# A change to a kernel

A Trainium2 kernel in raw Bass. Each change is traced through the code before it is run; then its result is given, and at the end why.

## The inputs

From the reference program:

~~~python
D_MODEL = 1024
BATCH = 1
SEQ = 512
DEPTH = 1
DEC_BATCH = 8
DEC_SEQ = 8
PAST_LEN = 4096
PAGE_SIZE = 128
HG_HEADS = 8
HG_DK = D_MODEL // HG_HEADS
HG_DV = HG_DK
HG_WIDTH = HG_HEADS * HG_DK
HG_CHUNK = 32
NSA_HEADS = 16
NSA_HD = D_MODEL // NSA_HEADS
NSA_KV_HEADS = 4
NSA_GROUP = NSA_HEADS // NSA_KV_HEADS
NSA_WIDTH = NSA_HEADS * NSA_HD
KV_WIDTH = NSA_KV_HEADS * NSA_HD
N_NSA_BRANCH = 3
CMP_BLOCK = 32
SEL_BLOCK = 64
SEL_TOPK = 8
WINDOW = 512
Q_BLOCK = 128
SEL_Q_BLOCK = 64
FORCE_BONUS = 1.0e4
ATT_SCALE = NSA_HD ** -0.5
N_BRANCH = 2
D_FF = 2816
CONV_W = 3
EPS = 1e-6
NEG = -1e30
IN_SPLITS = (HG_WIDTH,) * 4 + (NSA_WIDTH,) + (KV_WIDTH,) * 6 + (NSA_HEADS * N_NSA_BRANCH, N_BRANCH * D_MODEL)
IN_COLS = sum(IN_SPLITS)
IN_OFFSETS = [int(o) for o in np.cumsum(IN_SPLITS)[:-1]]
kernel_name = 'hybrid_hgrn2_nsa_convffn_step'
_drawn_inputs = setup_inputs
def setup_inputs(seed: int = 0) -> dict:
    key = jax.random.key(seed)
    ks = jax.random.split(key, 24)
    f32 = jnp.float32
    n_pages = PAST_LEN // PAGE_SIZE
    n_used = DEC_BATCH * n_pages
    n_pool = (5 * n_used + 3) // 4
    wb = min(WINDOW, PAST_LEN)
    nrm = lambda k, shape, s: jax.random.normal(k, shape, f32) * s
    page_table = jax.random.permutation(ks[0], n_pool)[:n_used].reshape(DEC_BATCH, n_pages).astype(jnp.int32)
    return {
        'x_prompt': nrm(ks[1], (BATCH, SEQ, D_MODEL), 1.0),
        'x_sample': nrm(ks[2], (DEC_BATCH, DEC_SEQ, D_MODEL), 1.0),
        'cache_cmp_kv': nrm(ks[3], (DEPTH, n_pool, PAGE_SIZE, 2, NSA_KV_HEADS, NSA_HD), 1.0),
        'cache_sel_kv': nrm(ks[4], (DEPTH, n_pool, PAGE_SIZE, 2, NSA_KV_HEADS, NSA_HD), 1.0),
        'page_table': page_table,
        'state_win_kv': nrm(ks[5], (DEPTH, DEC_BATCH, wb, 2, NSA_KV_HEADS, NSA_HD), 1.0),
        'state_hgrn': nrm(ks[6], (DEPTH, DEC_BATCH, HG_HEADS, HG_DK, HG_DV), 0.5),
        'state_conv': nrm(ks[7], (DEPTH, DEC_BATCH, CONV_W - 1, 2 * D_FF), 1.0),
        'w_in': nrm(ks[8], (DEPTH, D_MODEL, IN_COLS), D_MODEL ** -0.5),
        'hg_lb_logits': nrm(ks[9], (DEPTH + 1, HG_WIDTH), 0.1),
        'hg_norm_g': 1.0 + nrm(ks[10], (DEPTH, HG_DV), 0.05),
        'w_out': nrm(ks[11], (DEPTH, D_MODEL, D_MODEL), D_MODEL ** -0.5),
        'w_up': nrm(ks[12], (DEPTH, D_MODEL, 2 * D_FF), D_MODEL ** -0.5),
        'conv_w': nrm(ks[13], (DEPTH, CONV_W, 2 * D_FF), 0.5),
        'conv_b': nrm(ks[14], (DEPTH, 2 * D_FF), 0.01),
        'w_down': nrm(ks[15], (DEPTH, D_FF, D_MODEL), D_FF ** -0.5),
        'g_pre_mix': 1.0 + nrm(ks[16], (DEPTH, D_MODEL), 0.05),
        'g_post_mix': 1.0 + nrm(ks[17], (DEPTH, D_MODEL), 0.05),
        'g_pre_ffn': 1.0 + nrm(ks[18], (DEPTH, D_MODEL), 0.05),
        'g_post_ffn': 1.0 + nrm(ks[19], (DEPTH, D_MODEL), 0.05),
    }
def setup_inputs(seed=0):
    import zlib
    import numpy as np
    out = dict(_drawn_inputs(seed))
    spreads = {}
    factors = {'conv_b': 6.082}
    for name, (base, spread) in spreads.items():
        noise = np.random.default_rng([zlib.crc32(name.encode()), seed]).standard_normal(out[name].shape)
        drawn = base * np.exp(spread * noise) if base else spread * noise
        out[name] = __import__('jax').numpy.asarray(drawn.astype(out[name].dtype))
    for name, factor in factors.items():
        out[name] = (out[name] * factor).astype(out[name].dtype)
    return out
~~~

## The kernel

This version passes the check below. Parts that the changes do not touch are left out, as marked.

~~~python
import numpy as np
import concourse.bass as bass
from concourse import mybir
from contextlib import ExitStack
F32 = mybir.dt.float32
BF16 = mybir.dt.bfloat16
U32 = mybir.dt.uint32
I32 = mybir.dt.int32
ALU = mybir.AluOpType
ACT = mybir.ActivationFunctionType
AX = mybir.AxisListType
P = 128
D = 1024
T = 512
SB = 8
ST = 8
S = SB * ST
N = T + S
NHF = N // 2
KD = D // P
PT = T // P
TT = PT + 1
TR = [P] * PT + [S]
HH = 8
CH = 32
NCH = T // CH
CPT = P // CH
NH, G, R, HD = 16, 4, 4, 64
KV = G * HD
BR = 3
CB = 32
PB = T // CB
NPG = 32
SELB = 64
NSB = NPG * P // SELB
WIN = 512
FF = 2816
NF = FF // P
EPS = 1e-6
NEG = -1.0e30
BONUS = 1.0e4
SCALE = HD ** -0.5
WB = 256
O_HQ, O_HF, O_HI, O_HG, O_NQ, O_KV = 0, D, 2 * D, 3 * D, 4 * D, 5 * D
O_NG = O_KV + 6 * KV
O_MG = O_NG + NH * BR
C_KS, C_VS, C_KW, C_VW = 2 * KV, 3 * KV, 4 * KV, 5 * KV
NSLOT = 4
U_KV = 4 * HH
U_KT = U_KV + 18
U_CM = U_KT + 4
U_NQ = U_CM + 1
U_NG = U_NQ + 8
U_MG = U_NG + 1
U_UP = U_MG + 16
B_KV = 4 * HH
B_NQ = B_KV + 6
B_NG = B_NQ + 4
B_MG = B_NG + 1
B_WO = B_MG + 8
B_UP = B_WO + 4
B_DN = B_UP + NF
DN_T = [(0, 4), (4, 4), (8, 4), (12, 4), (16, 4), (20, 2)]
PGC = 4
NPC = NPG // PGC
NC = NPC + 2
LAG = NC + 6
K_POOL = (0, 1, 2)
KAHEAD, VAHEAD = 4, 3
NKR, NVR = 6, 5
def wait(eng, semaphore, value):
    if value > 0:
        eng.wait_ge(semaphore, value)
def build(nc, x_p, x_s, cache_c, cache_s, ptab, win_kv, st_hg, st_cv, w_in, lb_lg, hg_g, w_out, w_up,
# ... lines 75 to 77 left out
    with ctx:
        def sb(name, shape, dt=F32):
            return ctx.enter_context(nc.sbuf_tensor(name, shape, dt))
        def sem(name):
            return ctx.enter_context(nc.semaphore(name))
# ... lines 83 to 116 left out
        q8f = sb("q8f", [P, 1])
        pidx = sb("pidx", [P, SB, 8], U32)
        gate = sb("gate", [P, TT, NH * BR])
        gateq = sb("gateq", [P, SB, BR])
# ... lines 121 to 127 left out
        M = 48892
        mem = sb("mem", [P, M])
        at = [0]
        def view(n, start=None):
            a = at[0] if start is None else start
            at[0] = a + n
            assert at[0] <= M, (at[0], M)
            return mem[:, a:a + n]
        hT = view(KD * N).rearrange("p (k n) -> p k n", n=N)
        a_ohg = at[0]
        ohg = view(KD * N).rearrange("p (k n) -> p k n", n=N)
        wring = view(NSLOT * KD * WB)
        wslot = [wring[:, s * KD * WB:(s + 1) * KD * WB] for s in range(NSLOT)]
        cmt = view(SB * 2 * KV).rearrange("p (b c) -> p b c", c=2 * KV)
        a_kvt = at[0]
        kvt = view(TT * 6 * KV).rearrange("p (i c) -> p i c", c=6 * KV)
        a_r = at[0]
        CROW = 4 * 2 * KV
        cring = [view(CROW, a_kvt + i * CROW) for i in range(3)]
        cpart = view(2 * KV)
        at[0] = a_r
        qb, gb, eb, rb, fb, xb = [[view(N) for _ in range(2)] for _ in range(6)]
        vt = [view(TT * P).rearrange("p (i c) -> p i c", c=P) for _ in range(2)]
        vm = [view(CPT * P).rearrange("p (c v) -> p c v", v=P) for _ in range(PT)]
        vms = view(SB * P).rearrange("p (b v) -> p b v", v=P)
        att = view(T).rearrange("p (i t) -> p i t", t=P)
        att_s = view(S)
        ktok = view(T).rearrange("p (i t) -> p i t", t=P)
        ktok_s = view(P)
        dec = [view(NCH + SB) for _ in range(2)]
        st = view((NCH + 1) * P).rearrange("p (c v) -> p c v", v=P)
        s0s = [view(SB * P).rearrange("p (b v) -> p b v", v=P) for _ in range(2)]
        s1s = view(SB * P).rearrange("p (b v) -> p b v", v=P)
        at[0] = a_r
        xt = [view(D) for _ in range(2)]
        xn = [view(D) for _ in range(2)]
        junk = view(D)
        crow = view(4 * P).rearrange("p (a c) -> p a c", c=P)
        ptb, ptc = view(SB * NPG).bitcast(I32), view(SB * NPG)
        at[0] = a_r
        onsa = view(KD * N).rearrange("p (k n) -> p k n", n=N)
        kT = view(4 * N).rearrange("p (b g n) -> p b g n", b=2, g=2)
        kcz = view(4 * PB).rearrange("p (g e c) -> p g e c", g=2, e=2)
        qbd = view(SB * 2 * S).rearrange("p (b g q) -> p b g q", b=SB, g=2)
        a_vcz = at[0]
        vcz = view(G * R * HD).rearrange("p (g r d) -> p g r d", g=G, r=R)
        a_d = at[0]
        nqT = view(KD * N).rearrange("p (k n) -> p k n", n=N)
        pr = [view(T) for _ in range(4)]
# ... lines 177 to 179 left out
        pcT = [view(T).rearrange("p (g t) -> p g t", t=P) for _ in range(2)]
        at[0] = a_d
        SELW = NPG * P + S
        SCW = SELW + WIN + S
        sc = [view(SCW), None]
        nr = NSLOT * KD * WB // (PGC * KV)
        ering = [wring[:, s * PGC * KV:(s + 1) * PGC * KV].rearrange("p (g c) -> p g c", c=KV)
                 for s in [(B_MG % NSLOT * (nr // NSLOT) + i) % nr for i in range(nr)]]
        ering += [view(PGC * KV).rearrange("p (g c) -> p g c", c=KV) for _ in range(NKR + NVR - len(ering))]
        kTs = [view(2 * PGC * P).rearrange("p (g n) -> p g n", g=2) for _ in range(2)]
        pTs = [view(PGC * P).rearrange("p (j q) -> p j q", q=P)]
# ... lines 191 to 196 left out
        at[0] = a_vcz
# ... lines 198 to 202 left out
        at[0] = a_x1
# ... lines 204 to 209 left out
        at[0] = a_r + KD * N
        mgb = [view(N) for _ in range(2)]
        junk2 = view(D)
        at[0] = a_f
        gT = view(NF * N).rearrange("p (j n) -> p j n", n=N)
        EXS = 2 + T
        EXT = EXS + SB * (ST + 2)
        ext = [[view(EXT) for _ in range(2)] for _ in range(2)]
        CVW = EXT - 2
# ... lines 219 to 221 left out
        NCO = 2 + 2 * SB
# ... lines 223 to 227 left out
        ps = ctx.enter_context(nc.psum_tensor("ps", [P, 8, 512], F32))
# ... lines 229 to 234 left out
        x_in = [sem("x_in0"), sem("x_in1")]
        rs_ok = sem("rs_ok")
        xn_ok = sem("xn_ok")
        xtr_ok = sem("xtr_ok")
        hT_ok = sem("hT_ok")
        w_in_s = [sem(f"w_in{i}") for i in range(NSLOT)]
        dnb_ok = sem("dnb_ok")
        proj = sem("proj")
        qg_ok = sem("qg_ok")
        cm_ok = sem("cm_ok")
        up_ok = sem("up_ok")
        ssum_ok = sem("ssum_ok")
        a_dn = sem("a_dn")
        v_dn = sem("v_dn")
        idx_ok = sem("idx_ok")
        cg_in = [sem(f"cg_in{i}") for i in range(3)]
        cg_used = sem("cg_used")
        ef_ok = sem("ef_ok")
        lf_ok = sem("lf_ok")
        d_ok = sem("d_ok")
        ex_ok = sem("ex_ok")
        eq_ok = sem("eq_ok")
        kq_ok = sem("kq_ok")
        vt_ok = sem("vt_ok")
        s0_in = [sem("s0_in0"), sem("s0_in1")]
        ktr_ok = sem("ktr_ok")
        ktok_ok = sem("ktok_ok")
        at_ok = sem("at_ok")
        att_ok = sem("att_ok")
        vm_ok = sem("vm_ok")
        u_ok = sem("u_ok")
# ... lines 266 to 342 left out
        gate_d = nc.dram_tensor("gate_scratch", (S, NH * BR), F32, kind="Internal").ap()
        cache_rows = cache_c.rearrange("l n (q r) h g d -> (l n q) (r h g d)", r=4)
# ... lines 345 to 352 left out
        def xrows(i):
            return xp2[i * P:(i + 1) * P, :] if i < PT else xs2
# ... lines 355 to 386 left out
        B_ALL = B_DN + 2 * len(DN_T)
# ... lines 388 to 391 left out
        def pu(u):
            return ps[:, 2 * (u % 2):2 * (u % 2) + 2, 0:NHF]
        def halves(v):
            return v.rearrange("p (a n) -> p a n", a=2)
# ... lines 396 to 415 left out
        UNITS = [(i, h + e, br) for i in range(PT) for h in range(0, NH, 2) for br in range(2) for e in range(2)]
        NU = len(UNITS)
        TLAG, VLAG = 4, 7
        NP = 5
        PIECES = [[(2 * 512 * k, 1024)] for k in range(4)] + [[(NPG * P, S), (SELW, WIN + S)]]
        def lands(ring, pages, window):
            n = []
            for kq in range(SB * (NPC + 1)):
                n.append((n[kq - ring] if kq >= ring else 0) + 16 * (pages if kq % (NPC + 1) < NPC else window))
            return n
        kland, gland = lands(NKR, PGC - len(K_POOL), 1), lands(NKR, len(K_POOL), 0)
        vland = lands(NVR, PGC, 1)
        def v_used(kq):
            bb, cc = divmod(kq - NVR, NPC + 1)
            return NC * bb + cc + 1
        NCST = 30
        WSEQ = [("wo", 0)] + [x for i in range(1, TT) for x in (("wo", i), ("tr", i - 1))] + [("tr", TT - 1)]
        def head(h):
            gp, e, r = h // 8, (h // 4) % 2, h % 4
            return gp, e, gp * 4 + r
        @block.sync
        def _(sp):
# ... lines 438 to 447 left out
            def weights(b):
                if b >= NSLOT:
                    sp.wait_ge(*block_used(b - NSLOT))
                for dst, src in wcols(b):
                    sp.dma_start(dst, src).then_inc(w_in_s[b % NSLOT], 16)
# ... lines 453 to 474 left out
            K_SP = [j for j in range(PGC) if j not in K_POOL]
# ... lines 476 to 518 left out
            sp.wait_ge(kvo_out, 16 * (5 + SB))
            sp.wait_ge(hgo_out, 32 * HH)
            sp.wait_ge(win_out, 16 * SB)
        @block.gpsimd
        def _(pool):
            g = nc.gpsimd
            done = [0]
            def c(ins):
                ins.then_inc(const, 1)
                done[0] += 1
# ... lines 529 to 532 left out
            c(g.iota(q4i[:, :], [[0, 1]], base=0, channel_multiplier=2))
            pool.wait_ge(const, done[0])
            def sel(v, pattern, base, mult, fill, op=ALU.is_ge):
                c(g.affine_select(out=v, in_=v, pattern=pattern, compare_op=op, fill=fill, base=base,
                                  channel_multiplier=mult))
# ... lines 538 to 546 left out
            sel(c16[:, 0, :], [[-1, ST]], 0, 1, NEG)
            sel(c16[:, 1, :], [[1, ST]], -1, -1, NEG)
            pool.wait_ge(const, done[0])
            sel(hmask[:, :].rearrange("p (c t) -> p c t", t=CH), [[-CH, CPT], [0, CH]], 0, 1, 0.0)
            sel(hmask_s[:, :].rearrange("p (c t) -> p c t", t=ST), [[-ST, SB], [0, ST]], 0, 1, 0.0)
            sel(cmask[:, :], [[CH, CPT]], CH - 1, -1, 0.0)
            sel(cmask_s[:, :], [[ST, SB]], ST - 1, -1, 0.0)
            assert done[0] == NCST, done[0]
            pool.wait_ge(idx_ok, 1)
            gathers = [0]
            def gather(n):
                for _ in range(n):
                    k = gathers[0]
                    if k == SB * 8:
                        return
                    wait(pool, cg_used, k - 2)
                    b, q = divmod(k, 8)
                    pool.indirect_dma_start(cring[k % 3], None, cache_rows,
                                            bass.IndirectOffsetOnAxis(pidx[:, b, q:q + 1], 0)).then_inc(cg_in[k % 3], 16)
                    gathers[0] += 1
            gather(3)
            for h in range(HH + 1):
                if h < HH:
                    wait(pool, ohg_ok, h - 1)
                    pool.dma_start(s0s[h % 2], st_hg[0, :, h, :, :].rearrange("b k v -> k b v")).then_inc(s0_in[h % 2], 16)
                if h > 0:
                    o = h - 1
                    vo = vt[o % 2]
                    pool.wait_ge(vt_ok, o + 1)
                    for i in range(PT):
                        if o:
                            pool.wait_ge(u_ok, 6 * (o - 1) + i + 1)
                        g.tensor_tensor(vm[i], vo[:, i, :].unsqueeze(1).to_broadcast([P, CPT, P]),
                                        cmask[:, :].unsqueeze(2).to_broadcast([P, CPT, P]), ALU.mult).then_inc(vm_ok, 1)
                    wait(pool, u_ok, 6 * o)
                    g.tensor_tensor(vms[0:S], vo[0:S, PT, :].unsqueeze(1).to_broadcast([S, SB, P]),
                                    cmask_s[:, :].unsqueeze(2).to_broadcast([S, SB, P]), ALU.mult).then_inc(vm_ok, 1)
                    if h < HH:
                        gather(4)
                    pool.wait_ge(st_ok, 5 * h)
                    pool.dma_start(hgo_p[0, 0, o, :, :], st[:, NCH, :]).then_inc(hgo_out, 16)
                    pool.dma_start(hgo_s[0, :, o, :, :].rearrange("b k v -> k b v"), s1s).then_inc(hgo_out, 16)
                if h < HH:
                    gather(8 - 4 * (h > 0))
            for b in range(SB):
                pool.dma_start(win_s[0, b, 0:WIN - ST].rearrange("w h g d -> w (h g d)"),
                               win_kv[0, b, ST:WIN].rearrange("w h g d -> w (h g d)")).then_inc(win_out, 16)
            def e_gather(kq):
                b, c = divmod(kq, NPC + 1)
                for j in K_POOL:
                    i = b * NPG + c * PGC + j
                    pool.indirect_dma_start(kring[kq % NKR][:, j, :], None, pool_rows,
                                            bass.IndirectOffsetOnAxis(sidx[:, i:i + 1], 0)).then_inc(pg_g[kq % NKR], 16)
            pool.wait_ge(proj, U_NG + 1)
            for kq in range(KAHEAD):
                e_gather(kq)
            for n, (i, h, br) in enumerate(UNITS):
                if n % 2:
                    continue
                pool.wait_ge(cf_ok, n + 1)
                v = pr[n % 4][:, 0:(i + 1) * P]
                g.tensor_scalar(v, v, ssm[:, n % 4:n % 4 + 1], gate[:, i, BR * h + 1 + br:BR * h + 2 + br], ALU.mult, ALU.mult)\
                    .then_inc(pn_ok[0], 1)
            pool.wait_ge(pv_ok, NU)
            pool.wait_ge(qbd_ok, 1)
            for s in range(NC * SB + LAG):
                b, c = divmod(s + KAHEAD, NC)
                if b < SB and c < NPC:
                    kq = b * (NPC + 1) + c
                    if kq >= KAHEAD:
                        wait(pool, ek_ok, kq - NKR + 1)
                        e_gather(kq)
            for j in range(NF):
                pool.wait_ge(ext_ok, j + 1)
                wait(pool, cot_ok, j - 1)
                for a in range(2):
                    e, o = ext[j % 2][a], cog[j % 2][:, a * NCO:(a + 1) * NCO]
# ... lines 624 to 628 left out
        def _(act):
            a = nc.scalar
            n_a = [0]
            def link(ins):
                ins.then_inc(a_dn, 1)
                n_a[0] += 1
                act.wait_ge(a_dn, n_a[0])
# ... lines 636 to 640 left out
            def factor(rows, ss, rs):
                link(a.activation(rs, ss, ACT.Ln, scale=1.0 / D, bias=epsc[0:rows]))
                a.activation(rs, rs, ACT.Exp, scale=-0.5).then_inc(rs_ok, 1)
# ... lines 644 to 649 left out
            def unit(u):
                act.wait_ge(proj, u + 1)
            def h_sig(h, k, buf):
                u = 4 * h + k
                unit(u)
                if k == 0:
                    wait(act, ohg_ok, h - 1)
                a.activation(halves(buf[h % 2]), pu(u), ACT.Sigmoid).then_inc(eq_ok, 1)
            def h_ef(h):
                u = 4 * h + 1
                unit(u)
                a.activation(halves(rb[h % 2]), pu(u), ACT.Sigmoid)
                a.activation(halves(eb[h % 2]), pu(u), ACT.Sigmoid, scale=-1.0).then_inc(ef_ok, 1)
            def h_lf(h):
                act.wait_ge(ef_ok, h + 1)
                a.activation(fb[h % 2], rb[h % 2], ACT.Ln, scale=oml[:, h:h + 1], bias=lb[:, h:h + 1]).then_inc(lf_ok, 1)
            def h_v(h):
                u = 4 * h + 2
                unit(u)
                b0 = 2 * (u % 2)
                a.activation(vt[h % 2][:, 0:PT, :], ps[:, b0, :].rearrange("p (i c) -> p i c", c=P), ACT.Copy)
                a.activation(vt[h % 2][0:S, PT, :], ps[0:S, b0 + 1, 0:P], ACT.Copy).then_inc(vt_ok, 1)
            def h_exps(h):
                act.wait_ge(d_ok, h + 1)
                x, f, r = xb[h % 2], fb[h % 2], rb[h % 2]
                link(a.activation(x, f, ACT.Exp))
                a.activation(f, f, ACT.Exp, scale=-1.0)
                a.activation(r, r, ACT.Exp).then_inc(ex_ok, 1)
            def h_ktok(h):
                act.wait_ge(ktr_ok, h + 1)
                a.activation(ktok, ps[:, 4, :].rearrange("p (i t) -> p i t", t=P), ACT.Copy)
                act.wait_ge(at_ok, h + 1)
                a.activation(ktok_s[0:S, :], ps[0:S, 6, 0:P], ACT.Copy).then_inc(ktok_ok, 1)
            def h_osq(h):
                act.wait_ge(o_ok, h + 1)
                a.activation(fb[h % 2][:, 0:T], ps[:, 7, :], ACT.Square)
                a.activation(fb[h % 2][:, T:N], ps[:, 6, 192:192 + S], ACT.Square).then_inc(osq_ok, 1)
            def h_rs(h):
                act.wait_ge(oss_ok, h + 1)
                act.wait_ge(kq_ok, h + 1)
                q = qb[h % 2]
                link(a.activation(halves(q), ps[:, 4:6, 0:NHF], ACT.Ln, scale=1.0 / P, bias=epsc[:, :]))
                a.activation(q, q, ACT.Exp, scale=-0.5).then_inc(ors_ok, 1)
            def kv_rows(u):
                b, k = divmod(u - U_KV, 3)
                unit(u)
                c0 = b * KV
                if k < 2:
                    ins = a.activation(kvt[:, 2 * k:2 * k + 2, c0:c0 + KV], ps[:, 2 * (u % 2):2 * (u % 2) + 2, 0:KV], ACT.Copy)
                else:
                    ins = a.activation(kvt[0:S, PT, c0:c0 + KV], ps[0:S, 2 * (u % 2), 0:KV], ACT.Copy)
                ins.then_inc(kv_ok, 1)
            for h in range(HH + 1):
                new, old = h < HH, h > 0
                if old:
                    h_sig(h - 1, 3, gb)
                if new:
                    h_sig(h, 0, qb)
                else:
                    act.wait_ge(cg_used, SB * 8)
                    kv_rows(U_KV)
                if old:
                    h_ktok(h - 1)
                if new:
                    h_ef(h)
                    h_lf(h)
                    h_v(h)
                    h_exps(h)
                else:
                    kv_rows(U_KV + 1)
                    kv_rows(U_KV + 2)
                if old:
                    h_osq(h - 1)
                if not new:
                    kv_rows(U_KV + 3)
                if old:
                    h_rs(h - 1)
            for u in range(U_KV + 4, U_KT):
                kv_rows(u)
            act.wait_ge(kv_ok, U_KT - U_KV)
            for k, (op, os) in enumerate(((cmp_p, cmp_s), (sel_p, sel_s), (win_p, None))):
                c0 = 2 * KV * k
                act.dma_start(op[0, 0].rearrange("(i p) h g d -> p i (h g d)", p=P), kvt[:, 0:PT, c0:c0 + 2 * KV]).then_inc(kvo_out, 16)
                if os is not None:
                    act.dma_start(os[0].rearrange("b t h g d -> (b t) (h g d)"), kvt[0:S, PT, c0:c0 + 2 * KV]).then_inc(kvo_out, 16)
            for b in range(SB):
                act.dma_start(win_s[0, b, WIN - ST:WIN].rearrange("w h g d -> w (h g d)"),
                              kvt[b * ST:(b + 1) * ST, PT, C_KW:C_KW + 2 * KV]).then_inc(kvo_out, 16)
            act.wait_ge(ohg_ok, HH)
            act.wait_ge(hgo_out, 32 * HH)
            for u in range(U_KT, U_CM):
                br, gp = divmod(u - U_KT, 2)
# ... lines 742 to 751 left out
            def c_exp(i):
                act.wait_ge(cms_ok, i + 1)
                a.activation(pcw, pcw, ACT.Exp).then_inc(cex_ok, 1)
            def c_evac(i):
                act.wait_ge(cpt_ok, i + 1)
                if i >= 2:
                    act.wait_ge(pv_ok, (i - 1) * NU // PT)
                a.activation(pcT[i % 2], ps[:, 7, :].rearrange("p (g t) -> p g t", t=P), ACT.Copy).then_inc(cpT_ok, 1)
# ... lines 760 to 779 left out
            def e_c2(b):
                act.wait_ge(c1_ok, b + 1)
                a.activation(kcs, cbank[:, 0:2 * P].rearrange("p (g n) -> p g n", g=2), ACT.Copy, scale=1.0 / CB).then_inc(c2_ok, 1)
            def e_c5(b):
                act.wait_ge(c4_ok, b + 1)
                a.activation(psm, cbank[:, 256:384], ACT.Exp, bias=cst2[:, 0:1], accum_out=cst2[:, 1:2]).then_inc(c5_ok, 1)
            def e_c7(b):
                act.wait_ge(c7_ok, b + 1)
                if b >= 2:
                    act.wait_ge(epv_ok, NC * (b - 2) + 1)
                a.activation(pscT[b % 2], cbank[:, 384:512], ACT.Copy).then_inc(c10_ok, 1)
            def e_exp(b, ks):
                for k in ks:
                    if k == 0:
                        act.wait_ge(enm_ok, b + 1)
                    for q, (o, n) in enumerate(PIECES[k]):
                        v = sc[b % 2][:, o:o + n]
                        ins = a.activation(v, v, ACT.Exp, bias=est[:, b % 2, 12 + (q > 0):13 + (q > 0)],
                                           accum_out=est[:, b % 2, 14 + k + (q > 0):15 + k + (q > 0)])
                if 4 in ks:
                    ins.then_inc(eex_ok, 1)
# ... lines 801 to 853 left out
            def f_out(j):
                act.wait_ge(cot_ok, j + 1)
                a.activation(cvo.rearrange("p (a c) -> p a c", a=2)[:, :, j * P:(j + 1) * P],
                             ps[0:NCO, 6 + j % 2, 0:2 * P].rearrange("p (a c) -> p a c", a=2), ACT.Copy).then_inc(cvo_ok, 1)
# ... lines 858 to 891 left out
        def _(dve):
            v = nc.vector
            n_v = [0]
            def mark(ins):
                ins.then_inc(v_dn, 1)
                n_v[0] += 1
            def link(ins):
                mark(ins)
                dve.wait_ge(v_dn, n_v[0])
# ... lines 901 to 930 left out
            dve.wait_ge(actc, 1)
            link(v.tensor_tensor(lbt[:, 0, :], lbt[:, 1, :], lbt[:, 2, :], ALU.add))
            link(v.reciprocal(lbt[:, 0, :], lbt[:, 0, :]))
            link(v.tensor_tensor(lb[:, :], lbt[:, 1, :], lbt[:, 0, :], ALU.mult))
            link(v.tensor_scalar(oml[:, :], lb[:, :], -1.0, 1.0, ALU.mult, ALU.add))
            dve.wait_ge(econst, 2)
            link(v.tensor_copy(pen8[:, :, :], ps[:, 6, 0:2 * ST].rearrange("p (a t) -> p a t", a=2)))
# ... lines 938 to 940 left out
            def norm_tile(i):
                n = TR[i]
                dve.wait_ge(rs_ok, i + 1)
                wait(dve, xtr_ok, i - 1)
                v.tensor_scalar(xn[i % 2][0:n, :], xt[i % 2][0:n, :], st_rs[0:n, 0, i:i + 1], None, ALU.mult).then_inc(xn_ok, 1)
            def tile_out(i, pairn, gcol, count):
                n = TR[i]
                dve.wait_ge(xtr_ok, count)
                src = ps[:, 2 * pairn:2 * pairn + 2, :].rearrange("p a (k n) -> p (a k) n", n=P)[:, :, 0:n]
                v.tensor_tensor(hT[:, :, i * P:i * P + n], src, par[:, gcol:gcol + 8].unsqueeze(2).to_broadcast([P, KD, n]),
                                ALU.mult).then_inc(hT_ok, 1)
            norm_tile(0)
            for i in range(TT):
                if i + 1 < TT:
                    norm_tile(i + 1)
                tile_out(i, i % 2, 0, i + 1)
            mark(v.memset(att, 0.0))
            mark(v.memset(att_s, 0.0))
            sums = [0]
            def rowsum(n):
                for _ in range(n):
                    k = sums[0]
                    if k == SB * 8:
                        return
                    b, q = divmod(k, 8)
                    dve.wait_ge(cg_in[k % 3], 16 * (k // 3 + 1))
                    out = cmt[:, b, :] if q == 0 else cpart
                    ins = v.tensor_reduce(out, cring[k % 3].rearrange("p (r c) -> p c r", r=4), AX.X, ALU.add)
                    ins.then_inc(cg_used, 1)
                    dve.wait_ge(cg_used, k + 1)
                    if q:
                        link(v.tensor_tensor(cmt[:, b, :], cmt[:, b, :], cpart, ALU.add))
                    sums[0] += 1
            def prep2(h):
                r, f = rb[h % 2], fb[h % 2]
                dve.wait_ge(lf_ok, h + 1)
                link(v.tensor_tensor_scan(r, scanm[:, :], f, 0.0, ALU.mult, ALU.add))
                for (o, m, c, t) in ((0, T, NCH, CH), (T, S, SB, ST)):
                    rv = r[:, o:o + m].rearrange("p (c t) -> p c t", t=t)
                    ins = v.tensor_tensor(f[:, o:o + m].rearrange("p (c t) -> p c t", t=t), rv,
                                          rv[:, :, t - 1:t].to_broadcast([P, c, t]), ALU.subtract)
                ins.then_inc(d_ok, 1)
            def silu(h, k, buf, count):
                u = 4 * h + k
                b = buf[h % 2]
                dve.wait_ge(eq_ok, count)
                v.tensor_tensor(halves(b), pu(u), halves(b), ALU.mult).then_inc(qg_ok, 1)
            def kq(h):
                q, e, r, f, x = qb[h % 2], eb[h % 2], rb[h % 2], fb[h % 2], xb[h % 2]
                dve.wait_ge(ex_ok, h + 1)
                dve.wait_ge(qg_ok, 2 * h + 1)
                for (o, m, t, k, n) in ((0, T, CH, 0, NCH), (T, S, ST, NCH, SB)):
                    mark(v.tensor_copy(dec[h % 2][:, k:k + n], r[:, o:o + m].rearrange("p (c t) -> p c t", t=t)[:, :, t - 1]))
                dve.wait_ge(v_dn, n_v[0])
                v.scalar_tensor_tensor(e, e, oml[:, h:h + 1], f, ALU.mult, ALU.mult)
                v.tensor_tensor(x, x, q, ALU.mult)
                v.tensor_tensor(r, r, q, ALU.mult).then_inc(kq_ok, 1)
            def masked(h):
                dve.wait_ge(at_ok, h + 1)
                v.copy_predicated(att, hmask[:, :].bitcast(U32).unsqueeze(1).to_broadcast([P, PT, P]),
                                  ps[:, 5, :].rearrange("p (i t) -> p i t", t=P))
                dve.wait_ge(ktok_ok, h + 1)
                v.copy_predicated(att_s[0:S, :], hmask_s[:, :].bitcast(U32), ps[0:S, 6, 128:128 + S]).then_inc(att_ok, 1)
            def states(h):
                d = dec[h % 2]
                wait(dve, hgo_out, 32 * h)
                for i in range(PT):
                    dve.wait_ge(u_ok, 6 * h + i + 1)
                    for c in range(CPT):
                        k = i * CPT + c
                        up = ps[:, 4 + i % 2, c * P:(c + 1) * P]
                        if k == 0:
                            ins = v.tensor_copy(st[:, 1, :], up)
                        else:
                            ins = v.scalar_tensor_tensor(st[:, k + 1, :], st[:, k, :], d[:, k:k + 1], up, ALU.mult, ALU.add)
                        if c < CPT - 1:
                            link(ins)
                    ins.then_inc(st_ok, 1)
                    dve.wait_ge(st_ok, 5 * h + i + 1)
                dve.wait_ge(s0_in[h % 2], 16 * (h // 2 + 1))
                for b in range(SB):
                    if b % 4 == 0:
                        dve.wait_ge(u_ok, 6 * h + 5 + b // 4)
                    ins = v.scalar_tensor_tensor(s1s[:, b, :], s0s[h % 2][:, b, :], d[:, NCH + b:NCH + b + 1],
                                                 ps[:, 4 + b // 4, (b % 4) * P:(b % 4 + 1) * P], ALU.mult, ALU.add)
                ins.then_inc(st_ok, 1)
            def head_out(h):
                q = qb[h % 2]
                dve.wait_ge(ors_ok, h + 1)
                dve.wait_ge(qg_ok, 2 * h + 2)
                v.scalar_tensor_tensor(q[:, 0:T], ps[:, 7, :], par[:, 32:33], q[:, 0:T], ALU.mult, ALU.mult)
                link(v.scalar_tensor_tensor(q[:, T:N], ps[:, 6, 192:192 + S], par[:, 32:33], q[:, T:N], ALU.mult, ALU.mult))
                v.tensor_tensor(ohg[:, h, :], q, gb[h % 2], ALU.mult).then_inc(ohg_ok, 1)
            for h in range(HH + 1):
                new, old = h < HH, h > 0
                if old:
                    silu(h - 1, 3, gb, 2 * h)
                if new:
                    silu(h, 0, qb, 2 * h + 1)
                if old:
                    masked(h - 1)
                if new:
                    rowsum(2)
                if old:
                    states(h - 1)
                if new:
                    prep2(h)
                    rowsum(3)
                    kq(h)
                    rowsum(3)
                if old:
                    head_out(h - 1)
            dve.wait_ge(ohg_ok, HH)
            dve.wait_ge(hgo_out, 32 * HH)
            mark(v.memset(kcz, 0.0))
            link(v.memset(vcz, 0.0))
            dve.wait_ge(proj, U_CM + 1)
            b0 = 2 * (U_CM % 2)
            for e in range(2):
                v.tensor_copy(kcz[64 * e:64 * e + 64, :, e, :], ps[64 * e:64 * e + 64, b0, 0:2 * PB].rearrange("p (g c) -> p g c", g=2))
            for r in range(R):
                ins = v.tensor_copy(vcz[CB * r:CB * r + CB, :, r, :], ps[CB * r:CB * r + CB, b0 + 1, 0:KV].rearrange("p (g d) -> p g d", g=G))
            ins.then_inc(cm_ok, 1)
            link(v.memset(qbd, 0.0))
            dve.wait_ge(nq_ok, 8)
            for gp in range(2):
                for e in range(2):
                    for r in range(R):
# ... lines 1069 to 1074 left out
            def c_scores(i):
                wait(dve, cpr_ok, i)
                dve.wait_ge(csc_ok, i + 1)
                for gp in range(2):
                    mark(v.tensor_tensor(pcw[:, 8 * gp:8 * gp + 8, :].rearrange("p (e r) c -> p e r c", e=2),
                                         ps[:, 7, gp * P:(gp + 1) * P].rearrange("p (r e c) -> p e r c", r=R, e=2),
                                         cpen[:, i:i + 1, :].unsqueeze(1).to_broadcast([P, 2, R, PB]), ALU.add))
                dve.wait_ge(v_dn, n_v[0])
                link(v.tensor_reduce(cst1[:, 0, :], pcw, AX.X, ALU.max))
                v.tensor_tensor(pcw, pcw, cst1[:, 0, :].unsqueeze(2).to_broadcast([P, NH, PB]), ALU.subtract).then_inc(cms_ok, 1)
            def c_probs(i):
                dve.wait_ge(cex_ok, i + 1)
                link(v.tensor_tensor(pcw, pcw, cm01[:, i:i + 1, :].to_broadcast([P, NH, PB]), ALU.mult))
                link(v.tensor_reduce(cst1[:, 1, :], pcw, AX.X, ALU.add))
                link(v.tensor_scalar(cst1[:, 1, :], cst1[:, 1, :], 1e-30, None, ALU.max))
                link(v.reciprocal(cst1[:, 1, :], cst1[:, 1, :]))
                link(v.tensor_tensor(cst1[:, 2, :], cst1[:, 1, :], gv[:, i, :, 0], ALU.mult))
                wait(dve, cpt_ok, i)
                v.tensor_tensor(pcm[:, :, 0:PB], pcw, cst1[:, 2, :].unsqueeze(2).to_broadcast([P, NH, PB]), ALU.mult).then_inc(cpr_ok, 1)
            def pair_out(k):
                i, hp = divmod(k, NH // 2)
                dve.wait_ge(pv_ok, 4 * (k + 1))
                v.tensor_copy(onsa[:, hp, i * P:(i + 1) * P], ps[:, 5 + k % 2, 0:P]).then_inc(on_ok, 1)
# ... lines 1098 to 1100 left out
            for n in range(NU + VLAG + 1):
                if n < NU:
                    i, h, br = UNITS[n]
                    dve.wait_ge(sc_ok, n + 1)
                    wait(dve, p_ok, n - 3)
                    v.tensor_reduce(nmx[:, n % 4:n % 4 + 1], ps[:, n % 3, 0:(i + 1) * P], AX.X, ALU.max, negate=True).then_inc(nm_ok, 1)
                m = n - 2
                if 0 <= m < NU:
# ... lines 1109 to 1123 left out
            def e_c4(b):
                dve.wait_ge(c3_ok, b + 1)
                v.tensor_reduce(cst2[:, 0:1], cbank[:, 256:384], AX.X, ALU.max, negate=True).then_inc(c4_ok, 1)
            def e_c6(b):
                dve.wait_ge(c5_ok, b + 1)
                link(v.reciprocal(cst2[:, 2:3], cst2[:, 1:2]))
                link(v.tensor_scalar(psm, psm, cst2[:, 2:3], None, ALU.mult))
                wait(dve, c7_ok, b)
                v.tensor_scalar(psg, psm, gateq[:, b, 0:1], 1.0 / CB, ALU.mult, ALU.mult)
                pv2 = psm.rearrange("p (s c) -> p s c", c=2)
                v.tensor_tensor(pair, pv2[:, :, 0], pv2[:, :, 1], ALU.add).then_inc(c6_ok, 1)
            def e_c8(b):
                q = G * ST
                dve.wait_ge(c7_ok, b + 1)
                dve.wait_ge(c10_ok, b + 1)
                wait(dve, c9_ok, b)
                v.memset(imp[0:q, NSB:NSB + 1], BONUS)
                v.tensor_copy(imp[0:q, 1:NSB], cbank[0:q, 1:NSB])
                link(v.tensor_scalar(imp[0:q, 0:1], cbank[0:q, 0:1], BONUS, None, ALU.add))
                link(v.max(out=est[0:q, 0, 24:32], in_=imp[0:q, :]))
                link(v.match_replace(out=imr[0:q, :], in_to_replace=est[0:q, 0, 24:32], in_values=imp[0:q, :], imm_value=-1.0))
                link(v.tensor_tensor(pen32[0:q, :], imr[0:q, :], imp[0:q, :], ALU.is_equal))
                v.tensor_scalar(pen32[0:q, :], pen32[0:q, :], NEG, None, ALU.mult).then_inc(c8_ok, 1)
            def e_c10(b):
                dve.wait_ge(c9_ok, b + 1)
                v.tensor_copy(penq[b % 2], cbank[:, 64:64 + NSB + 1]).then_inc(pq_ok, 1)
                dve.wait_ge(pq_ok, b + 1)
            def e_scale(b, pieces):
                for k in pieces:
                    for q, (a, n) in enumerate(PIECES[k]):
                        x = sc[b % 2][:, a:a + n]
                        ins = v.tensor_scalar(x, x, est[:, b % 2, 20 + (q > 0):21 + (q > 0)], None, ALU.mult)
                    ins.then_inc(epn_ok, 1)
            def e_out(b):
                dve.wait_ge(epv_ok, NC * (b + 1))
                for g in range(G):
                    q = R * ST
                    ins = v.tensor_copy(osb[q * g:q * g + q, b, :], obank[q * g:q * g + q, HD * (g % 2):HD * (g % 2) + HD])
                ins.then_inc(eo_ok, 1)
# ... lines 1163 to 1169 left out
            for s in range(NC * SB + LAG + 1):
# ... lines 1171 to 1175 left out
                if b < SB:
# ... lines 1177 to 1182 left out
                    if c < NPC:
                        link(v.tensor_tensor(w[:, c * 512:(c + 1) * 512].rearrange("p (s k) -> p s k", k=SELB),
                                             bank.rearrange("p (s k) -> p s k", k=SELB),
                                             penq[b % 2][:, 8 * c:8 * c + 8].unsqueeze(2).to_broadcast([P, 8, SELB]), ALU.add))
                        v.tensor_reduce(x[:, c:c + 1], w[:, c * 512:(c + 1) * 512], AX.X, ALU.max).then_inc(esc_ok, 1)
                    elif c == NPC:
                        v.tensor_tensor(w[:, SELW:SELW + ST], bank[:, 0:ST], pen8[:, 1, :], ALU.add)
                        link(v.tensor_copy(w[:, SELW + ST:SELW + WIN], bank[:, ST:WIN]))
                        v.tensor_reduce(x[:, 10:11], w[:, SELW:SELW + WIN], AX.X, ALU.max).then_inc(esc_ok, 1)
                    else:
                        mark(v.tensor_tensor(w[:, NPG * P:SELW], bank[:, 0:S], pnew[:, b, :], ALU.add))
                        link(v.tensor_tensor(w[:, SELW + WIN:SCW], bank[:, S:2 * S], pnew[:, b, :], ALU.add))
                        mark(v.tensor_reduce(x[:, 8:9], w[:, NPG * P:SELW], AX.X, ALU.max))
                        v.tensor_reduce(x[:, 11:12], w[:, SELW + WIN:SCW], AX.X, ALU.max).then_inc(esc_ok, 1)
                        dve.wait_ge(esc_ok, s + 1)
                        v.tensor_reduce(x[:, 12:13], x[:, 0:9], AX.X, ALU.max, negate=True)
                        v.tensor_reduce(x[:, 13:14], x[:, 10:12], AX.X, ALU.max, negate=True).then_inc(enm_ok, 1)
                if c == 4 and 0 < b <= SB:
                    y = est[:, (b - 1) % 2, :]
# ... lines 1202 to 1222 left out
            for u in range(U_MG, U_UP):
# ... lines 1224 to 1229 left out
                else:
# ... lines 1231 to 1233 left out
                    link(v.tensor_tensor(m, onsa[:, j, :], m, ALU.mult))
                    v.tensor_tensor(ohg[:, j, :], ohg[:, j, :], m, ALU.add).then_inc(u_hT, 1)
            dve.wait_ge(par_in, 16 * 8)
            for i in range(TT + 1):
                if i < TT:
# ... lines 1239 to 1244 left out
                    link(v.scalar_tensor_tensor(hv.rearrange("p (a c) -> p a c", a=2), ps[0:n, 2 * w:2 * w + 2, :],
                                                st_rs[0:n, 1, i:i + 1], gqm[0:n].rearrange("p (a c) -> p a c", a=2), ALU.mult, ALU.mult))
                    v.tensor_tensor(x1[0:n, i, :], hv, xr[i % 2][0:n], ALU.add).then_inc(x1_ok, 1)
                if i >= 1:
                    tile_out(i - 1, WSEQ.index(("tr", i - 1)) % 4, 8, TT + i)
                if i < TT:
                    dve.wait_ge(rs_ok, TT + 2 * i + 2)
                    v.tensor_scalar(hv, x1[0:n, i, :], st_rs[0:n, 2, i:i + 1], None, ALU.mult).then_inc(xn_ok, 1)
            for j in range(NF):
                dve.wait_ge(ext_ok, j + 1)
# ... lines 1255 to 1275 left out
            def half_sums(i):
                n = TR[i]
                dve.wait_ge(fo_ok, TT + i + 1)
                v.tensor_tensor(st_ss[0:n, 3, i:i + 1], st_ss[0:n, 3, i:i + 1], st_ss[0:n, 0, i:i + 1], ALU.add).then_inc(ssum_ok, 1)
            half_sums(0)
            for i in range(TT):
# ... lines 1282 to 1295 left out
        def _(pe):
            t = nc.tensor
            def weights(b):
                pe.wait_ge(w_in_s[b % NSLOT], landed[b])
# ... lines 1300 to 1325 left out
            def feature(u, lhs):
                banks_free(u)
                for a in range(2):
                    for k in range(KD):
                        mm = t.matmul(ps[:, 2 * (u % 2) + a, 0:NHF], lhs(k), hT[:, k, a * NHF:(a + 1) * NHF],
                                      start=(k == 0), stop=(k == KD - 1))
                mm.then_inc(proj, 1)
            def rows(u, k3, b):
                banks_free(u)
                w = wslot[b % NSLOT].rearrange("p (k c) -> p k c", c=WB)
                for a, i in enumerate(range(2 * k3, min(2 * k3 + 2, TT))):
                    n = TR[i]
                    for k in range(KD):
                        mm = t.matmul(ps[0:n, 2 * (u % 2) + a, 0:WB], hT[:, k, i * P:i * P + n], w[:, k, :],
                                      start=(k == 0), stop=(k == KD - 1))
                mm.then_inc(proj, 1)
            def wcol(b, m):
                w = wslot[b % NSLOT].rearrange("p (k c) -> p k c", c=WB)
                return lambda k: w[:, k, m * P:(m + 1) * P]
# ... lines 1345 to 1367 left out
            def transposes(i, pairn, src):
                n = TR[i]
                for k in range(KD):
                    mm = t.transpose(ps[:, 2 * pairn + k // 4, (k % 4) * P:(k % 4) * P + n], src[0:n, k * P:(k + 1) * P],
                                     ident[0:n, 0:n])
                mm.then_inc(xtr_ok, 1)
# ... lines 1374 to 1390 left out
            def h_updates(h, tiles):
                if tiles[0] == 0:
                    pe.wait_ge(ktok_ok, h + 1)
                    pe.wait_ge(att_ok, h + 1)
                for i in tiles:
                    pe.wait_ge(vm_ok, 5 * h + i + 1)
                    if i >= 2:
                        pe.wait_ge(st_ok, 5 * h + i - 1)
                    t.matmul(ps[:, 4 + i % 2, :], ktok[:, i, :], vm[i].rearrange("p c v -> p (c v)"), start=True, stop=True)\
                        .then_inc(u_ok, 1)
            def h_updates_s(h):
                pe.wait_ge(vm_ok, 5 * h + 5)
                for a in range(2):
                    pe.wait_ge(st_ok, 5 * h + 3 + a)
                    t.matmul(ps[:, 4 + a, :], ktok_s[0:S, :], vms[0:S, 4 * a:4 * a + 4, :].rearrange("p b v -> p (b v)"),
                             start=True, stop=True).then_inc(u_ok, 1)
# ... lines 1407 to 1425 left out
            def h_sums(h):
                pe.wait_ge(osq_ok, h + 1)
                pe.wait_ge(st_ok, 5 * h + 5)
                for a in range(2):
                    mm = t.matmul(ps[:, 4 + a, 0:NHF], ones[:, :], fb[h % 2][:, a * NHF:(a + 1) * NHF], start=True, stop=True)
                mm.then_inc(oss_ok, 1)
            def kv_unit(u):
                b, k = divmod(u - U_KV, 3)
                if k == 0:
                    weights(B_KV + b)
                rows(u, k, B_KV + b)
            pe.wait_ge(hT_ok, TT)
            def h_first(h):
                h_updates(h, (0, 1))
            def h_rest(h):
                if h == HH - 1:
                    h_updates(h, (2, 3))
                h_updates_s(h)
                h_out(h)
            STAGES = (h_keys, h_first, h_rest, h_sums)
# ... lines 1446 to 1489 left out
            def c_scores(i):
                if i:
                    pe.wait_ge(cpT_ok, i)
                for j in range(8):
                    gp = j // R
                    mm = t.matmul(ps[:, 7, j * 2 * PB:(j + 1) * 2 * PB], nqT[:, j, i * P:(i + 1) * P],
                                  kcz[:, gp, :, :].rearrange("p e c -> p (e c)"), start=True, stop=True)
                mm.then_inc(csc_ok, 1)
            def c_transposes(i):
                pe.wait_ge(cpr_ok, i + 1)
                for g in range(G):
                    mm = t.transpose(ps[:, 7, g * P:(g + 1) * P], pcm[:, g * R:(g + 1) * R, :].rearrange("p r c -> p (r c)"), ident[:, :])
                mm.then_inc(cpt_ok, 1)
# ... lines 1503 to 1552 left out
            def e_c1(b):
                wait(pe, pq_ok, b)
                for gp in range(2):
                    mm = t.transpose(cbank[:, gp * P:(gp + 1) * P], cmt[:, b, gp * P:(gp + 1) * P], ident[:, :])
                mm.then_inc(c1_ok, 1)
            def e_c3(b):
                pe.wait_ge(c2_ok, b + 1)
                for gp in range(2):
                    mm = t.matmul(cbank[64 * gp:64 * gp + 64, 256:384], qbd[:, b, gp, :], kcs[:, gp, :], start=True, stop=True)
                mm.then_inc(c3_ok, 1)
            def e_c7(b):
                pe.wait_ge(c6_ok, b + 1)
                t.transpose(cbank[:, 384:512], psg, ident[:, :])
                t.matmul(cbank[0:G * ST, 0:NSB], rmat[:, :], pair, start=True, stop=True).then_inc(c7_ok, 1)
            def e_c9(b):
                pe.wait_ge(c8_ok, b + 1)
                t.matmul(cbank[:, 64:64 + NSB + 1], rmatT[:, :], pen32[0:G * ST, :], start=True, stop=True).then_inc(c9_ok, 1)
# ... lines 1570 to 1661 left out
            for idx, (what, i) in enumerate(WSEQ):
                w = idx % 4
                if idx >= 4:
                    ww, j = WSEQ[idx - 4]
                    pe.wait_ge(x1_ok if ww == "wo" else hT_ok, j + 1 if ww == "wo" else TT + j + 1)
                n = TR[i]
                if what == "tr":
# ... lines 1669 to 1680 left out
            def cin(j):
                wait(pe, ext_ok, j - 1)
                for x in range(2):
                    mm = t.transpose(ps[:, 4 + j % 2, x * 2 * SB:(x + 1) * 2 * SB], cvi[:, x * FF + j * P:x * FF + (j + 1) * P],
                                     ident[0:2 * SB, 0:2 * SB])
                mm.then_inc(cin_ok, 1)
            def cot(j):
                pe.wait_ge(cog_ok, j + 1)
                wait(pe, cvo_ok, j - 1)
                for x in range(2):
                    mm = t.transpose(ps[0:NCO, 6 + j % 2, x * P:(x + 1) * P], cog[j % 2][:, x * NCO:(x + 1) * NCO], ident[:, :])
                mm.then_inc(cot_ok, 1)
# ... lines 1693 to 1733 left out
_INS = ['x_prompt', 'x_sample', 'cache_cmp_kv', 'cache_sel_kv', 'page_table', 'state_win_kv', 'state_hgrn', 'state_conv',
        'w_in', 'hg_lb_logits', 'hg_norm_g', 'w_out', 'w_up', 'conv_w', 'conv_b', 'w_down',
        'g_pre_mix', 'g_post_mix', 'g_pre_ffn', 'g_post_ffn']
_OUTS = [(1, T, D), (SB, ST, D), (1, 1, T, 2, G, HD), (1, SB, ST, 2, G, HD), (1, 1, T, 2, G, HD), (1, SB, ST, 2, G, HD),
         (1, 1, WIN, 2, G, HD), (1, SB, WIN, 2, G, HD), (1, 1, HH, P, P), (1, SB, HH, P, P), (1, 1, 2, 2 * FF), (1, SB, 2, 2 * FF)]
def kernel(**inputs):
# ... lines 1740 to 1743 left out
    for name in _INS:
        a = np.ascontiguousarray(inputs[name])
        arrays[f"in_{name}"] = a
        args.append(nc.dram_tensor(f"in_{name}", a.shape, mybir.dt.from_np(a.dtype), kind="ExternalInput").ap())
    for i, shape in enumerate(_OUTS):
        args.append(nc.dram_tensor(f"out_{i}", shape, F32, kind="ExternalOutput").ap())
# ... lines 1750 to 1753 left out
~~~

## The check

Each version is built for the chip and then run in the instruction-level simulator with its race detector on. The run must end, and the outputs must be finite and agree with the reference within bounds. A version can fail by a data race, a semaphore race, a deadlock, NaN or inf, wrong values, a read of memory that it has not written, or a refusal by the build. The simulator fills memory that was never written with NaN and refuses most reads of bytes that still belong to an earlier tile.

## Change 1, to the kernel above

~~~diff
--- before.py
+++ after.py
@@ -143,9 +143,9 @@
         kvt = view(TT * 6 * KV).rearrange("p (i c) -> p i c", c=6 * KV)
         a_r = at[0]
         CROW = 4 * 2 * KV
-        cring = [view(CROW, a_kvt + i * CROW) for i in range(3)]
-        cpart = view(2 * KV)
-        at[0] = a_r
+        cacc = [view(CROW, a_kvt + i * CROW) for i in range(4)]
+        a_h = at[0]
+        assert a_h >= a_r
         qb, gb, eb, rb, fb, xb = [[view(N) for _ in range(2)] for _ in range(6)]
         vt = [view(TT * P).rearrange("p (i c) -> p i c", c=P) for _ in range(2)]
         vm = [view(CPT * P).rearrange("p (c v) -> p c v", v=P) for _ in range(PT)]
@@ -158,7 +158,7 @@
         st = view((NCH + 1) * P).rearrange("p (c v) -> p c v", v=P)
         s0s = [view(SB * P).rearrange("p (b v) -> p b v", v=P) for _ in range(2)]
         s1s = view(SB * P).rearrange("p (b v) -> p b v", v=P)
-        at[0] = a_r
+        at[0] = a_h
         xt = [view(D) for _ in range(2)]
         xn = [view(D) for _ in range(2)]
         junk = view(D)
@@ -247,7 +247,7 @@
         a_dn = sem("a_dn")
         v_dn = sem("v_dn")
         idx_ok = sem("idx_ok")
-        cg_in = [sem(f"cg_in{i}") for i in range(3)]
+        ca_in = [sem(f"ca_in{i}") for i in range(4)]
         cg_used = sem("cg_used")
         ef_ok = sem("ef_ok")
         lf_ok = sem("lf_ok")
@@ -559,12 +559,19 @@
                     k = gathers[0]
                     if k == SB * 8:
                         return
-                    wait(pool, cg_used, k - 2)
-                    b, q = divmod(k, 8)
-                    pool.indirect_dma_start(cring[k % 3], None, cache_rows,
-                                            bass.IndirectOffsetOnAxis(pidx[:, b, q:q + 1], 0)).then_inc(cg_in[k % 3], 16)
+                    half, q, a = k // 32, k // 4 % 8, k % 4
+                    b = 4 * half + a
+                    if q == 0:
+                        wait(pool, cg_used, b - 3)
+                        pool.indirect_dma_start(cacc[a], None, cache_rows,
+                                                bass.IndirectOffsetOnAxis(pidx[:, b, q:q + 1], 0)).then_inc(ca_in[a], 16)
+                    else:
+                        pool.wait_ge(ca_in[a], 16 * (8 * half + q))
+                        pool.indirect_dma_start(cacc[a], None, cache_rows,
+                                                bass.IndirectOffsetOnAxis(pidx[:, b, q:q + 1], 0),
+                                                compute_op=ALU.add).then_inc(ca_in[a], 16)
                     gathers[0] += 1
-            gather(3)
+            gather(4)
             for h in range(HH + 1):
                 if h < HH:
                     wait(pool, ohg_ok, h - 1)
@@ -706,7 +713,7 @@
                 if new:
                     h_sig(h, 0, qb)
                 else:
-                    act.wait_ge(cg_used, SB * 8)
+                    act.wait_ge(cg_used, SB)
                     kv_rows(U_KV)
                 if old:
                     h_ktok(h - 1)
@@ -959,17 +966,11 @@
             sums = [0]
             def rowsum(n):
                 for _ in range(n):
-                    k = sums[0]
-                    if k == SB * 8:
-                        return
-                    b, q = divmod(k, 8)
-                    dve.wait_ge(cg_in[k % 3], 16 * (k // 3 + 1))
-                    out = cmt[:, b, :] if q == 0 else cpart
-                    ins = v.tensor_reduce(out, cring[k % 3].rearrange("p (r c) -> p c r", r=4), AX.X, ALU.add)
-                    ins.then_inc(cg_used, 1)
-                    dve.wait_ge(cg_used, k + 1)
-                    if q:
-                        link(v.tensor_tensor(cmt[:, b, :], cmt[:, b, :], cpart, ALU.add))
+                    b = sums[0]
+                    acc = cacc[b % 4]
+                    dve.wait_ge(ca_in[b % 4], 16 * 8 * (b // 4 + 1))
+                    link(v.tensor_tensor(acc[:, 0:4 * KV], acc[:, 0:4 * KV], acc[:, 4 * KV:8 * KV], ALU.add))
+                    v.tensor_tensor(cmt[:, b, :], acc[:, 0:2 * KV], acc[:, 2 * KV:4 * KV], ALU.add).then_inc(cg_used, 1)
                     sums[0] += 1
             def prep2(h):
                 r, f = rb[h % 2], fb[h % 2]
@@ -1037,19 +1038,18 @@
                     silu(h - 1, 3, gb, 2 * h)
                 if new:
                     silu(h, 0, qb, 2 * h + 1)
+                if h == HH:
+                    rowsum(4)
                 if old:
                     masked(h - 1)
-                if new:
-                    rowsum(2)
-                if old:
                     states(h - 1)
                 if new:
                     prep2(h)
-                    rowsum(3)
                     kq(h)
-                    rowsum(3)
                 if old:
                     head_out(h - 1)
+                if h == HH // 2 - 1:
+                    rowsum(4)
             dve.wait_ge(ohg_ok, HH)
             dve.wait_ge(hgo_out, 32 * HH)
             mark(v.memset(kcz, 0.0))
~~~

### Trace

1. Hunks in order.
 - Views: `cring` (3) and `cpart` go. `cacc`, four views of CROW from `a_kvt`, comes, with `a_h = at[0]`, and the head buffers now start there.
 - The second `at[0] = a_r` becomes `a_h`: `xt`, `xn`, `junk`, `crow`, `ptb`, `ptc`.
 - Semaphores: `cg_in[3]` becomes `ca_in[4]`.
 - Pool `gather`: new order (half, q, a), accumulating DMAs, and a first call of 4.
 - ACT: waits on `cg_used` for SB instead of SB * 8.
 - DVE `rowsum`: two adds per sample into `cmt`, with `cg_used` counted per sample.
 - DVE head loop: rowsum(2/3/3) replaced by rowsum(4) at h = 8 (before `masked`) and at the end of h = 3.

2. Layout. `kvt` is 5*1536 = 7680 words and CROW is 2048, so `cacc` covers `a_kvt` to `a_kvt+8192`, which is 512 words past `a_r`. With hT 4608, ohg 4608, wring 8192, cmt 4096 and kvt 7680, a_r = 29184 and a_h = 29696. Head buffers: 6912 + 1280 + 2048 + 1024 + 512 + 64 + 512 + 128 + 48 + 2176 + 2048 + 1024 = 17776. The end is 47472, below M = 48892, and the assert on `a_h` holds. Space closes.

3. Does `cacc[3]` hit a live buffer at a_r..a_r+512? Both `xt` and `qb` now start at a_h, so nothing of the norm or head phases lies there. `onsa` starts at a_r. Its printed DVE writer, `pair_out`, comes after the head loop and behind `pv_ok`. `kvt` is written by ACT only after `act.wait_ge(cg_used, SB)`. The `xt` group and the head group move together, so their mutual overlap is unchanged.

4. Do the shifted head buffers newly meet a later view? `s1s` is now 46448..47472. Later views from `a_d` = 38208 put the extra `ering` views at 42944..46016 and `kTs` at 46016..48064. Pool gathers wait for `proj` U_NG + 1. ACT and DVE both wait for `ohg_ok` HH and `hgo_out` 32 * HH before moving on, and that covers the last reads of `st` and `s1s`. The SP loader is partly left out. The printed extents of `ering` end below the shifted part of `s1s`, and they overlapped head storage before the shift as well. Nothing printed breaks.

5. Gather indices. k = 0..3: half 0, q 0, a 0..3, b 0..3. k = 4: q 1, a 0. k = 31: q 7, a 3. k = 32: half 1, q 0, b 4. k = 63: q 7, b 7. Each (b, q) occurs once, and slot a = b % 4 matches `cacc[b % 4]` in `rowsum`.

6. Are two accumulates into one slot ordered? The Trainium skill's DMA page warns that an accumulate reads its destination and writes later, so an overlapping write can be lost, and that the semaphore of the earlier DMA must be awaited. Before q the line is `pool.wait_ge(ca_in[a], 16 * (8 * half + q))`. For half 0, q 1 that is 16, exactly the plain gather. For half 1, q 7 it is 240, or 15 DMAs. Each slot has its own semaphore and at most one DMA in flight, so no later increment can fill an earlier wait.

7. Reuse of a slot at half 1, q 0: `wait(pool, cg_used, b - 3)` gives 1..4 for b = 4..7. `cg_used` reaches a + 1 on the last add reading `cacc[a]`, and that add follows DVE's own wait for `ca_in` 128. The plain gather is therefore behind both the readers and all eight earlier DMAs.

8. Is the accumulating gather legal? It is issued from Pool, where the same page places accumulate during DMA; the page also speaks of indirect accumulates. Source and destination are float32, so there is no cast. A row has 2048 elements, equal to the CCE maximum it gives. Destinations are one row per partition, all distinct. The first DMA at q 0 is a plain copy, so nothing unwritten is added to.

9. Rowsum arithmetic. KV = 256. The first add folds words 1024..2047 onto 0..1023. The second adds 0..511 and 512..1023 into `cmt[:, b, :]`. That is the sum over r = 0..3 of 512 columns, after the DMA summed over q. The old code formed the same sum in another order, an fp32 rounding difference only. The first add is in `link`, so the second reads finished data. Both inputs of each add start at partition 0, hence in one quadrant.

10. The old DVE self-wait on `cg_used` is gone. Who orders `cmt` before PE reads it in `e_c1`? ACT waits for `cg_used` 8, and later ACT instructions raise `cpT_ok`, on which PE waits in its `c_scores(i)` before the e phase. The chain DVE to ACT to PE covers all eight samples. The last `cacc` reads come before the `kvt` writes by that same ACT wait.

11. Did the removed calls carry needed waits for neighbours? `prep2` links its scan. `kq` waits on `ex_ok`, `qg_ok` 2h+1 and `v_dn`. `head_out` waits on `ors_ok` and `qg_ok` 2h+2. `dec[h % 2]`, rewritten two heads later, lies behind `ors_ok`, whose chain includes PE's `st_ok` 5h+5. Each closes by a line of its own.

12. Deadlock at the middle. Pool issues 4, then 8 at h = 0 (12); h = 1 brings 20, h = 2 brings 28, and h = 3's first `gather(4)` brings 32. That call stands before `pool.wait_ge(st_ok, 15)`, and its only waits are on DMAs already issued. Pool then reaches k = 32 and needs `cg_used` 1..4. DVE supplies these at the end of its h = 3 iteration, after `head_out(2)`. Do `states(2)` or `head_out(2)` need Pool past k = 32? `states(2)` needs `hgo_out` 64, from heads 0 and 1, and `s0_in` of head 2, all issued earlier. The vm tiles for head 2 precede the `gather(4)`. `head_out(2)` depends on sums from PE and ACT for head 2. Pool's vm tiles of head 3 come at h = 4, and the printed `h_updates` needs them only for head 3; the interleaving inside `h_keys` and `h_out` is left out. No cycle in what is printed.

13. Deadlock at the end. Counts go 36 after h = 3, then 44, 52, 60, and 64 at the first `gather(4)` of h = 7, before its `st_ok` 35 wait. The later call returns at `k == SB * 8`. DVE's `rowsum(4)` at h = 8 waits for `ca_in` 256, already issued. It follows `silu(7, 3)`, which needs ACT's `h_sig(7, 3)`, and ACT issues that before its wait for `cg_used` 8. ACT then gets 8 before it must serve `h_ktok(7)`, which `masked(7)` awaits. Had the rowsum stood after `masked`, ACT and DVE would have blocked each other; the line `if h == HH: rowsum(4)` ahead of it closes that.

14. Leftovers: `rowsum` lost its early return, but it is called twice with 4, giving exactly b = 0..7. No printed line still names `cring`, `cpart` or `cg_in`.

15. Weighing: no fault is met. The riskiest new access is the repeated read-modify-write of one slot by DMA, closed by `pool.wait_ge(ca_in[a], 16 * (8 * half + q))`; next is the slot reuse, closed by the wait on `cg_used`. Left-out lines and builder acceptance of the accumulate operand leave some doubt. The forecast is a pass.

Verdict before the run: it passes the check (chance of passing: 84 in 100).

### Result

The version passed the check. It also gave the right result on a Trainium2 chip.

## Why change 1 passed

A near version deadlocked:

~~~text
DeadlockException: Deadlock detected!
simulate(): machine quiescent with 14 timeline(s) still parked — deadlock:
  Core 0: ACT waits for DVE, DVE waits for ACT.
  Core 0: ACT is stuck at I-4945 (EventSemaphore, just before kernel.py:705): cg_used (Sem129) is 4 and must be >= 8. DVE I-7578 (TensorTensor, kernel.py:973) would add 1, but comes 2 instructions after I-7574, where DVE is stuck; 3 more instructions would add to it.
  Core 0: DVE is stuck at I-7574 (CopyPredicated, kernel.py:1004): ktok_ok (Sem140) is 7 and must be >= 8. ACT I-4950 (Activation, kernel.py:689) would add 1, but co
~~~

From that version to this one:

~~~diff
--- before.py
+++ after.py
@@ -1039,9 +1039,8 @@
                 if new:
                     silu(h, 0, qb, 2 * h + 1)
-                if old:
-                    masked(h - 1)
                 if h == HH:
                     rowsum(4)
                 if old:
+                    masked(h - 1)
                     states(h - 1)
                 if new:
~~~

The tightest place is h = 8. ACT runs `h_sig(h - 1, 3, gb)`, then `act.wait_ge(cg_used, SB)`, because `cacc` covers the bytes of `kvt`, and only later `h_ktok(h - 1)`, which raises `ktok_ok` to 8. On DVE, `masked(h - 1)` waits for that `ktok_ok`. So the second `rowsum(4)`, which takes `cg_used` from 4 to 8, must come before `masked`. The line `if h == HH:` with its `rowsum(4)` stands there. Its own needs are met: `silu(h - 1, 3, gb, 2 * h)` rests on the `h_sig` ahead of ACT's wait, and Pool has issued all 64 gathers by its h = 7.

The near version had `masked` first. Its message shows exactly that: ACT stuck with `cg_used` at 4 of 8, DVE stuck at a CopyPredicated with `ktok_ok` at 7 of 8, the TensorTensor that would add to `cg_used` behind it. The deciding rule comes from the code and the message: each engine's stream stops at an unmet wait.

The other risk, eight gathers per sample into one slot, is closed by `pool.wait_ge(ca_in[a], 16 * (8 * half + q))`. A skill page says an accumulate reads its destination and writes later, so the earlier DMA's semaphore must be awaited.

The trace in hindsight. Step 13 decided it: it set ACT's wait for `cg_used` 8 against `masked(7)` and foresaw that the other order would block both engines, which the near version's message confirms. Step 6 closed the accumulates, with 240 as the last wait, rightly counted. Steps 4 and 12 leaned in part on left-out code (the SP loader, `h_keys`, `h_out`). The result settles those doubts for this version, and the doubt whether the build accepts `compute_op=ALU.add` on the indirect gather; the separate chip run gave the right result too.

To carry over. When a change moves work that raises a semaphore past another wait on the same engine, list what the waiting engine must still issue before that wait can be met; here the last row sums had to precede `masked`.
